# Two-layer modulated transformer with attention, pooling and product-key expert layers

A Trainium2 kernel in raw Bass, and a series of changes to it. Each change is traced through the code, then its result is given.

PE walks the list from `order_of_units()`: class A units alternate between the two `bankA` tensors and class D units between the two `bankD` tensors. `a_full` and `d_full` count units that PE has finished, while `a_free` (raised by ACT) and `d_free` (raised by the vector engine) count units taken out of PSUM, and PE starts unit n only when unit n - 2 is freed. SP streams weight chunks into the two halves of `wch`, reusing a half after the last unit of the chunk two places earlier. `ada` and `adat` units compute the modulation parts in `mod`, to which `modulation` adds a bias before they serve as shifts, scales and gates. Attention, pooling, key routing and the expert sums then update `xT`, and a final norm writes the output.

## The inputs

The reference program's inputs, by name, type and shape:

~~~text
x_prompt: float32 [1, 128, 1024]
x_sample: float32 [1, 512, 1024]
cache_k: float32 [1, 1, 128, 2, 128]
cache_v: float32 [1, 1, 128, 2, 128]
c: float32 [1, 1024]
c_ctx: float32 [1024]
ada_w: float32 [2, 1024, 6144]
ada_b: float32 [2, 6144]
norm_mix_g: float32 [2, 1024]
norm_ffn_g: float32 [2, 1024]
final_norm_g: float32 [1024]
attn_w_qkv: float32 [1, 1024, 1536]
attn_q_norm_g: float32 [1, 128]
attn_k_norm_g: float32 [1, 128]
attn_w_o: float32 [1, 1024, 1024]
pool_w: float32 [1, 4, 256, 256]
pool_scale: float32 [1, 1024]
peer_wq: float32 [2, 1024, 2048]
peer_keys: float32 [2, 8, 2, 128, 128]
peer_u: float32 [2, 16384, 1024]
peer_v: float32 [2, 16384, 1024]
~~~

## The kernel

This version passes the check below. Parts that the changes do not touch are left out, as marked.

~~~python
from contextlib import ExitStack
import numpy as np
import concourse.bass as bass
from concourse import mybir
ALU = mybir.AluOpType
ACT = mybir.ActivationFunctionType
AX = mybir.AxisListType
F32 = mybir.dt.float32
U32 = mybir.dt.uint32
P = 128
D = 1024
K = D // P
DEPTH = 2
TS, TP = 512, 128
T = TS + TP
TILES = T // P
SEGS = ((0, TS), (TS, T))
NH, NKV, HD = 8, 2, 128
KT = (P + TS) // P
SCALE = HD ** -0.5
EPS = 1e-6
WINDOWS = (2, 4, 8, 16)
PH, NKEY, TOPK = 8, 128, 16
HP = 2 * PH
NE = NKEY * NKEY
CH = 512
NADA = 6 * D // CH
NMIX = 2 * D // CH
PAD = 8
PW = PAD + TS + 2 * PAD + TP + PAD
PSEG = ((PAD, PAD + TS), (3 * PAD + TS, 3 * PAD + T))
LOWEST = -3.0e38
RING = 4
ROWS = 8
ITERS = P // ROWS
GROUP = 4
GROUPS = NKEY // GROUP
ST = TS // P
TB = 64
HOT = 4
SLOTS = 4
TILE_ORDER = (TILES - 1,) + tuple(range(ST))
F32R = mybir.dt.float32r
O_C = 0
O_B = O_C + 2 * K
O_G = O_B + DEPTH * 6 * K
O_H = O_G + 5 * K
O_PS = O_H + 2
N_SMALL = O_PS + K
C_ID, C_ONE, C_ROT, C_IO = 0, P, 2 * P, 3 * P
N_CONST = 4 * P
ADA_FIRST = [(0, j) for j in range(NMIX)]
ADA_LATER = [(0, j) for j in range(NMIX, NADA)] + [(1, j) for j in range(NADA)]
def order_of_units():
    def ada(some, i):
        return ([(("ada",) + some[i], "A")] if i < len(some) else []) + ([(("adat",) + some[i - 1], "A")] if i else [])
    o = []
    for i in range(NMIX + 1):
        o += ada(ADA_FIRST, i)
    o += [(("norm", 0), "A")]
    for s in range(NH + NKV + 2):
        if s < NH + NKV:
            o.append((("proj", s), "A"))
        if 1 <= s < NH + NKV + 1:
            o.append((("hsum", s - 1), "A"))
        if s >= 2:
            o.append((("rot", s - 2), "D"))
    o += [(("v", t), "A") for t in range(TILES)]
    n_att = NH * TILES
    for n in range(n_att + 3):
        if n < n_att:
            o.append((("score", n), "A"))
        if n // 2 < len(ADA_LATER):
            o.append((("adat" if n % 2 else "ada",) + ADA_LATER[n // 2], "A"))
        if 2 <= n < n_att + 2:
            o.append((("pt", n - 2), "D"))
        if n >= 3 and (n - 3) % TILES == TILES - 1:
            o.append((("pv", (n - 3) // TILES), "A"))
    o += [(("wo", m), "D") for m in range(K)]
    for L in range(DEPTH):
        if L:
            o += [(("norm", 2), "A")]
            o += [(("pool", m), "D") for m in range(K)]
        o += [(("norm", 2 * L + 1), "A")]
        o += [(("wq", L, c), "A") for c in range(HP)]
        o += [(("htok", L), "A"), (("ob", L), "D")]
    o += [(("norm", 4), "A")]
    return o
def build(nc, ins, outs):
    xT_d, small_d, const_d, trig_d, inv_d, ck_d, cv_d, ada_d, qkv_d, wo_d, pw_d, wq_d, keys_d, u_d, v_d, uT_d = ins
    y_d, nk_d, nv_d = outs
    ORDER = order_of_units()
    A, Dn = {}, {}
    for name, cls in ORDER:
        table = A if cls == "A" else Dn
        table[name] = len(table)
    chunks = [(("ada",) + a, ("ada",) + a) for a in ADA_FIRST]
    chunks += [(("qkv", 0), ("proj", 3)), (("qkv", 1), ("proj", 7)), (("qkv", 2), ("v", TILES - 1))]
    chunks += [(("ada",) + a, ("ada",) + a) for a in ADA_LATER]
    chunks += [(("wo", 0), ("wo", 3)), (("wo", 1), ("wo", 7))]
    chunks += [(("wq", 0, i), ("wq", 0, 4 * i + 3)) for i in range(4)]
    chunks += [(("pool",), ("pool", K - 1))]
    chunks += [(("wq", 1, i), ("wq", 1, 4 * i + 3)) for i in range(4)]
    CN = {c[0]: n for n, c in enumerate(chunks)}
    with ExitStack() as ctx:
        def sb(name, shape, dt=F32, where=None):
            return (where or ctx).enter_context(nc.sbuf_tensor(name, shape, dt))
        def sem(name):
            return ctx.enter_context(nc.semaphore(name))
        bankA = [ctx.enter_context(nc.psum_tensor(f"bankA{i}", [P, 1024], F32)) for i in range(2)]
        bankD = [ctx.enter_context(nc.psum_tensor(f"bankD{i}", [P, 1024], F32)) for i in range(2)]
        gates_d = nc.dram_tensor("gates_scratch", [TS // TB, P, NKEY, TB], F32).ap()
# ... lines 113 to 130 left out
        with ExitStack() as front:
            std = sb("std", [P, T], where=front)
            keys = sb("keys", [P, HP, NKEY], where=front)
            adar = sb("adar", [2, 2, CH], where=front)
            with ExitStack() as att:
                trig = sb("trig", [P, 2, TS], where=att)
# ... lines 137 to 145 left out
                qn = sb("qn", [P, 2, TS], where=att)
                ropes = sb("ropes", [P, 2, TS], where=att)
                smx = sb("smx", [P, 2, 4], where=att)
                with ExitStack() as wide:
                    qT = sb("qT", [P, HP, T], where=wide)
                    wch = sb("wch", [P, 2, K * CH], where=wide)
                    sq = sb("sq", [P, K, T], where=wide)
                with ExitStack() as gb:
                    pickT = sb("pickT", [P, 3, P], where=gb)
                    hot = sb("hot", [P, SLOTS, 2, HOT, P], where=gb)
                    gbuf = sb("gbuf", [P, 2, NKEY, TB], where=gb)
            QT, OT = qT[:, 0:NH, :], qT[:, NH:2 * NH, :]
            PT = sq[:, :, :].rearrange("p k t -> p (k t)").rearrange("p (b j q) -> p b j q", b=2, j=KT)
            with ExitStack() as rt:
                sc = sb("sc", [P, 2, TILES, NKEY], where=rt)
                sc2 = sb("sc2", [P, 2, TILES, NKEY], where=rt)
                cand = sb("cand", [P, TILES, TOPK * TOPK], where=rt)
                cand2 = sb("cand2", [P, TILES, TOPK * TOPK], where=rt)
                mask = sb("mask", [P, 2, TILES, TOPK, TOPK], where=rt)
                top = sb("top", [P, 2, TILES, TOPK], where=rt)
                topi = sb("topi", [P, 2, TILES, TOPK], U32, where=rt)
                topf = sb("topf", [P, 2, TILES, TOPK], where=rt)
                csv = sb("csv", [P, TILES, TOPK], where=rt)
                csi = sb("csi", [P, TILES, TOPK], U32, where=rt)
                pick = sb("pick", [P, 2, TILES * TOPK], U32, where=rt)
# ... lines 171 to 177 left out
        with ExitStack() as dn:
# ... lines 179 to 190 left out
            rows = sb("rows", [P, RING, D], where=dn)
            htok = sb("htok", [P, D], where=dn)
            acc = sb("acc", [P, 2, D], where=dn)
        abank = [bankA[i][:, 0:TS] for i in range(2)]
        obank = [bankD[i // 2][:, 512 * (i % 2):512 * (i % 2) + TS] for i in range(4)]
        small_ready = sem("small_ready")
        in_ready = sem("in_ready")
        att_in = sem("att_in")
        keys_ready = sem("keys_ready")
        inv_ready = sem("inv_ready")
        chunk_ready = [sem(f"chunk_ready{i}") for i in range(2)]
        row_ready = [sem(f"row_ready{i}") for i in range(RING)]
        a_full = sem("a_full")
        a_free = sem("a_free")
        d_full = sem("d_full")
        d_free = sem("d_free")
        cond_ready = sem("cond_ready")
        x_ready = sem("x_ready")
        sq_ready = sem("sq_ready")
        scaled = sem("scaled")
        h_ready = sem("h_ready")
        hsq_ready = sem("hsq_ready")
        qn_ready = sem("qn_ready")
        rope_done = sem("rope_done")
        negmax_ready = sem("negmax_ready")
        prob_ready = sem("prob_ready")
        pooled_ready = sem("pooled_ready")
        sc_full = sem("sc_full")
        sc_copied = sem("sc_copied")
        mask_ready = sem("mask_ready")
# ... lines 221 to 264 left out
        def _(sp):
            def source(name):
                if name[0] == "ada":
                    return ada_d[name[1], name[2]]
                if name[0] == "qkv":
                    return qkv_d[name[1]]
                if name[0] == "wo":
                    return wo_d[name[1]]
                if name[0] == "wq":
                    return wq_d[name[1], name[2]]
                return pw_d
            def store_gates(L):
                for b in range(TS // TB):
                    n = L * (TS // TB) + b
                    sp.wait_ge(g_out, (n + 1) * (TB // HOT) + 2)
                    sp.dma_start(gates_d[b], gbuf[:, b % 2, :, :]).then_inc(stored[b % 2], 16)
            def expert_loads(L):
                def load_u(q, e, slot):
                    sp.wait_ge(ul_ready, q + 1)
                    sp.dma_start(uraw[:, slot, :], uT_d[L, bass.ds(e, 1)].rearrange("o p n -> (o p) n")).then_inc(uraw_ready[slot], 16)
                def group(g, last=False):
                    for c in range(GROUP):
                        e = g * GROUP + c
                        q = e + L * NKEY
                        sp.wait_ge(vl_ready, q + 1)
                        sp.dma_start(vraw[:, c % 2, :], v_d[L, bass.ds(e * P, P), :] if not last
                                     else v_d[L, e * P:(e + 1) * P, :]).then_inc(vraw_ready[c % 2], 16)
                        if c % 2 == 0:
                            s2 = c // 2
                            sp.wait_ge(wm_ready, q + 2)
                            src = gates_d[:, :, bass.ds(e, 2), :] if not last else gates_d[:, :, e:e + 2, :]
                            sp.dma_start(gp[:, s2, :, :, :].rearrange("p b i t -> p b (i t)"),
                                         src.rearrange("b p i t -> p b (i t)")).then_inc(gp_ready[s2], 16)
                        if not (last and c >= 2):
                            load_u(q + 2, e + 2, c % 2)
                sp.wait_ge(dense_begun, L + 1)
                load_u(L * NKEY, 0, 0)
                load_u(L * NKEY + 1, 1, 1)
                with sp.Fori(0, GROUPS - 1) as g:
                    group(g)
                group(GROUPS - 1, last=True)
            for i in range(2):
                sp.sem_inc(stored[i], 16)
            sp.dma_start(small[:, :], small_d).then_inc(small_ready, 16)
            for n, (name, last) in enumerate(chunks):
                if n >= 2 and name not in (("pool",), ("wq", 1, 0)):
                    u = chunks[n - 2][1]
                    if u in A:
                        sp.wait_ge(a_full, A[u] + 1)
                    else:
                        sp.wait_ge(d_full, Dn[u] + 1)
                src = source(name)
                sp.dma_start(wch[:, n % 2, 0:src.shape[1]], src).then_inc(chunk_ready[n % 2], 16)
                if n == 0:
                    sp.dma_start(const[:, :], const_d).then_inc(in_ready, 16)
                    sp.dma_start(xT[:, :, :], xT_d).then_inc(in_ready, 16)
                    sp.dma_start(trig[:, :, :], trig_d).then_inc(att_in, 16)
                    sp.dma_start(kA[:, :, 0:P], ck_d).then_inc(att_in, 16)
                    sp.dma_start(vA[:, 0, :], cv_d).then_inc(att_in, 16)
                    sp.dma_start(keys[:, :, :], keys_d[0]).then_inc(keys_ready, 16)
                if name == ("wo", 1):
                    sp.wait_ge(rope_done, NH + NKV)
                    sp.dma_start(nk_d, kP[:, :, :]).then_inc(out_done, 16)
                    sp.wait_ge(a_free, A[("v", TILES - 1)] + 1)
                    sp.dma_start(nv_d, vP[:, :]).then_inc(out_done, 16)
                if name == ("wq", 0, 3) or name == ("wq", 1, 3):
                    L = name[1]
                    store_gates(L)
                    expert_loads(L)
                    if L == 0:
                        sp.wait_ge(d_full, Dn[("ob", 0)] + 1)
                        sp.dma_start(keys[:, :, :], keys_d[1]).then_inc(keys_ready, 16)
                        sp.dma_start(inv[:, :, :], inv_d).then_inc(inv_ready, 16)
            for k in range(K):
                sp.wait_ge(y_ready, k + 1)
                sp.dma_start(y_d[:, k, :], hT[:, k, :]).then_inc(out_done, 16)
            sp.wait_ge(out_done, (2 + K) * 16)
        @block.gpsimd
        def _(pool):
            pool.sem_inc(hotg_ready, 1)
            for L in range(DEPTH):
                with pool.Fori(0, PH) as h:
                    pool.wait_ge(mask_ready, h + (L * PH + 1))
                    pool.sem_inc(pool_passed, 1)
                    for c in range(2):
                        last = pool.tensor_tensor(
                            mask[:, c, :, :, :], mask[:, c, :, :, :],
                            topf[:, c, :, :].unsqueeze(2).to_broadcast([P, TILES, TOPK, TOPK]), ALU.mult)
                    last.then_inc(mask_scaled, 1)
                    pool.wait_ge(mask_scaled, h + (L * PH + 1))
# ... lines 355 to 359 left out
                with pool.Fori(1, TILES) as i:
                    pool.wait_ge(pickT_ready, i + L * ST)
                    pool.sem_inc(pool_passed, 1)
                    with pool.Fori(0, P // HOT // SLOTS) as k:
                        for b in range(SLOTS):
                            pool.wait_ge(hot_ready, (i - 1 + L * ST) * (P // HOT) + k * SLOTS + (b + 1))
                            pool.sem_inc(pool_passed, 1)
                            t0 = k * SLOTS * HOT + b * HOT
# ... lines 368 to 390 left out
        def _(act):
# ... lines 392 to 394 left out
            def scores(L, c):
                n = L * HP + c
                if n >= 2:
                    act.wait_ge(sc_used, n // 2)
                act.wait_ge(sc_full, n + 1)
                act.copy(sc[:, c % 2, :, :], bankD[c % 2][:, 0:T].rearrange("p (t n) -> p t n", n=NKEY)
                         ).then_inc(sc_copied, 1)
# ... lines 402 to 415 left out
            def experts(L):
                def split_u(q, b):
                    act.wait_ge(a_done, q + 1)
                    act.sem_inc(act_passed, 1)
                    act.wait_ge(uraw_ready[b], q * 8 + (16 - 8 * b))
                    act.copy(uh[:, b, :], uraw[:, b, :]).then_inc(uh_ready, 1)
                def group(g, last=False):
                    for c in range(GROUP):
                        q = g * GROUP + (c + L * NKEY)
                        act.wait_ge(out_full, g * K + (L * GROUPS * K + 1))
                        act.sem_inc(act_passed, 1)
                        act.wait_ge(vraw_ready[c % 2], q * 8 + (16 - 8 * (c % 2)))
                        act.copy(vh[:, c, :], vraw[:, c % 2, :]).then_inc(vh_ready, 1)
                        act.wait_ge(wl_ready, q + 1)
                        act.sem_inc(act_passed, 1)
                        act.wait_ge(a_done, q + 3)
                        act.activation(wt[:, c % 2, :], abank[c % 2], ACT.Gelu).then_inc(gelu_ready, 1)
                        act.wait_ge(wm_ready, q + 5)
                        act.copy(wh[:, c, :], wt[:, c % 2, :]).then_inc(wh_ready, 1)
                        if not (last and c >= 2):
                            split_u(q + 2, c % 2)
                split_u(L * NKEY, 0)
                split_u(L * NKEY + 1, 1)
                with act.Fori(0, ITERS) as g:
                    group(g)
                act.wait_ge(u_done, L + 1)
                act.activation(actg[:, :], aval[:, :], ACT.Gelu).then_inc(gelu_done, 1)
                with act.Fori(ITERS, GROUPS - 1) as g:
                    group(g)
                group(GROUPS - 1, last=True)
            act.sem_inc(gelu_ready, 2)
            act.sem_inc(g_out, 2)
            for name, cls in ORDER:
# ... lines 449 to 453 left out
                if kind == "norm":
# ... lines 455 to 458 left out
                    for k in range(K):
                        if i in (1, 3):
                            act.wait_ge(d_free, Dn[("wo", k) if i == 1 else ("pool", k | 1)] + 1)
                        elif i:
                            act.wait_ge(x_ready, (i // 2 - 1) * K + k + 1)
                        act.activation(sq[:, k, :], xT[:, k, :], ACT.Square).then_inc(sq_ready, 1)
                    act.wait_ge(a_full, n + 1)
                    act.activation(std[:, :], bank[:, 0:T], ACT.Sqrt, bias=epsb[:, 0:1],
                                   scale=1.0 / D).then_inc(a_free, 1)
                    if i < 4:
                        L, half = divmod(i, 2)
# ... lines 470 to 482 left out
                if kind == "htok":
                    scores(name[1], HP - 1)
                    route_copies(name[1])
                    act.wait_ge(dense_begun, name[1] + 1)
                act.wait_ge(a_full, n + 1)
                if kind == "ada":
                    act.copy(adar[:, name[2] % 2, :], bank[0:2, 0:CH]).then_inc(a_free, 1)
                elif kind == "adat":
                    L, j = name[1:]
                    act.copy(mod[:, L, j // 2, 4 * (j % 2):4 * (j % 2) + 4, :],
                             bank[:, 0:8].rearrange("p (m c) -> p m c", c=2)).then_inc(a_free, 1)
                elif kind == "proj":
                    b = name[1] % 2
                    act.activation(hsq[:, b, :], bank[:, 0:T], ACT.Square).then_inc(hsq_ready, 1)
                    act.copy(qraw[:, b, :], bank[:, 0:T]).then_inc(a_free, 1)
                elif kind == "hsum":
                    act.activation(hstd[:, name[1] % 2, :], bank[:, 0:T], ACT.Sqrt, bias=epsb[:, 0:1],
                                   scale=1.0 / HD).then_inc(a_free, 1)
                elif kind == "v":
                    dst = vA[:, 1 + name[1], :] if name[1] < TILES - 1 else vP[:, :]
                    act.copy(dst, bank[:, 0:NKV * HD]).then_inc(a_free, 1)
                elif kind == "score":
                    b = name[1] % 2
                    w = KT * P if name[1] % TILES < TILES - 1 else P
                    act.activation(prob[:, b, 0:w], bank[:, 0:w], ACT.Exp, bias=smx[:, b, 1:2],
                                   scale=SCALE, accum_out=smx[:, b, 2:3]).then_inc(a_free, 1)
                elif kind == "pv":
                    act.copy(OT[:, name[1], :], bank[:, 0:T]).then_inc(a_free, 1)
                elif kind == "wq":
                    act.copy(qT[:, name[2], :], bank[:, 0:T]).then_inc(a_free, 1)
                    if name[2]:
                        scores(name[1], name[2] - 1)
                elif kind == "htok":
                    act.copy(htok[:, :], bank[:, :]).then_inc(a_free, 1)
                    experts(name[1])
        @block.vector
        def _(v):
            steps = [0]
            def then(ins):
                steps[0] += 1
                ins.then_inc(step, 1)
                v.wait_ge(step, steps[0])
            def modulation(L, j0, j1, norms):
                bias = small[:, O_B + L * 6 * K:O_B + (L + 1) * 6 * K].rearrange("p (j k) -> p j k", j=6)
                v.wait_ge(a_free, A[("adat", L, j1 * D // CH - 1)] + 1)
                then(v.tensor_tensor(mod[:, L, j0:j1, :, :], mod[:, L, j0:j1, :, :],
                                     bias[:, j0:j1].unsqueeze(3).to_broadcast([P, j1 - j0, K, 2]), ALU.add))
                for n in norms:
                    g0 = O_G + (2 * L + n) * K
                    then(v.scalar_tensor_tensor(out=amod[:, L, n, :, :], in0=mod[:, L, 3 * n + 1, :, :], scalar=1.0,
                                                in1=small[:, g0:g0 + K].unsqueeze(2).to_broadcast([P, K, 2]),
                                                op0=ALU.add, op1=ALU.mult))
                if L == 1:
                    then(v.tensor_tensor(mod[:, L, 2, :, :], mod[:, L, 2, :, :],
                                         small[:, O_PS:O_PS + K].unsqueeze(2).to_broadcast([P, K, 2]), ALU.mult))
            def norm(i):
                L, n = divmod(i, 2)
                v.wait_ge(a_free, A[("norm", i)] + 1)
                then(v.reciprocal(std[:, :], std[:, :]))
                for k in range(K):
                    for c, (a, b) in enumerate(((0, T),) if i == 4 else SEGS):
                        gain = small[:, O_G + 4 * K + k:O_G + 4 * K + k + 1] if i == 4 else amod[:, L, n, k, c:c + 1]
                        last = v.scalar_tensor_tensor(out=hT[:, k, a:b], in0=xT[:, k, a:b], scalar=gain,
                                                      in1=std[:, a:b], op0=ALU.mult, op1=ALU.mult)
                    last.then_inc(y_ready if i == 4 else scaled, 1)
            def update(name, m, gate_of, ra=0, segs=SEGS):
                n = Dn[name]
                v.wait_ge(d_full, n + 1)
                for a, b in segs:
                    c = 0 if a < TS else 1
                    last = v.scalar_tensor_tensor(out=xT[:, m, a:b], in0=bankD[n % 2][:, a:b],
                                                  scalar=mod[:, gate_of[0], gate_of[1], m, c:c + 1],
                                                  in1=xT[:, m, a:b], op0=ALU.mult, op1=ALU.add)
                last.then_inc(d_free, 1)
            def attention():
                v.wait_ge(att_in, 48)
                def head_norm(s):
                    b = s % 2
                    v.wait_ge(a_free, A[("hsum", s)] + 1)
                    then(v.reciprocal(hstd[:, b, :], hstd[:, b, :]))
                    g = small[:, O_H + (s >= NH):O_H + (s >= NH) + 1]
# ... lines 564 to 584 left out
                def row_max(n):
                    w = KT * P if n % TILES < TILES - 1 else P
                    u = A[("score", n)]
                    if n >= 2:
                        v.wait_ge(prob_ready, n - 1)
                    v.wait_ge(a_full, u + 1)
                    then(v.tensor_reduce(smx[:, n % 2, 0:1], bankA[u % 2][:, 0:w], AX.X, ALU.max))
                    v.tensor_scalar(smx[:, n % 2, 1:2], smx[:, n % 2, 0:1], -SCALE, None, ALU.mult
                                    ).then_inc(negmax_ready, 1)
                def normalise(n):
                    w = KT * P if n % TILES < TILES - 1 else P
                    v.wait_ge(a_free, A[("score", n)] + 1)
                    then(v.reciprocal(smx[:, n % 2, 3:4], smx[:, n % 2, 2:3]))
                    v.tensor_scalar(prob[:, n % 2, 0:w], prob[:, n % 2, 0:w], smx[:, n % 2, 3:4], None, ALU.mult
                                    ).then_inc(prob_ready, 1)
                def keep_transposed(n):
                    h, t = divmod(n, TILES)
                    u = Dn[("pt", n)]
                    if t == 0 and h >= 2:
                        v.wait_ge(a_full, A[("pv", h - 2)] + 1)
                    v.wait_ge(d_full, u + 1)
                    if t < TILES - 1:
                        v.tensor_copy(PT[:, h % 2, :, t * P:(t + 1) * P],
                                      bankD[u % 2][:, 0:KT * P].rearrange("p (j q) -> p j q", q=P)).then_inc(d_free, 1)
                    else:
                        v.tensor_copy(PTp[:, h % 2, :], bankD[u % 2][:, 0:P]).then_inc(d_free, 1)
                for n in range(NH * TILES + 2):
                    if n < NH * TILES:
                        row_max(n)
                    if 1 <= n <= NH * TILES:
                        normalise(n - 1)
                    if n >= 2:
                        keep_transposed(n - 2)
                modulation(0, 2, 6, (1,))
                for m in range(K):
                    update(("wo", m), m, (0, 2))
            def pooling():
                v.wait_ge(inv_ready, 16)
                v.wait_ge(h_ready, 3 * K)
                then(v.memset(pad[:, :, :, :], 0.0))
                for j, win in enumerate(WINDOWS):
                    h2 = hT[:, 2 * j:2 * j + 2, :]
                    for c, (a, b) in enumerate(SEGS):
                        last = v.tensor_copy(pad[:, 0, :, PSEG[c][0]:PSEG[c][1]], h2[:, :, a:b])
                    then(last)
                    s, w, src = 1, PW, 0
                    while s < win:
                        w -= s
                        dst = 1 if src != 1 else 2
                        then(v.tensor_tensor(pad[:, dst, :, 0:w], pad[:, src, :, 0:w], pad[:, src, :, s:s + w], ALU.add))
                        s, src = 2 * s, dst
                    for c, (a, b) in enumerate(SEGS):
                        p0 = PSEG[c][0] - win // 2
                        last = v.tensor_tensor(sq[:, 2 * j:2 * j + 2, a:b], pad[:, src, :, p0:p0 + b - a],
                                               inv[:, j, a:b].unsqueeze(1).to_broadcast([P, 2, b - a]), ALU.mult)
                    then(last)
                    v.tensor_tensor(sq[:, 2 * j:2 * j + 2, :], sq[:, 2 * j:2 * j + 2, :], h2, ALU.subtract
                                    ).then_inc(pooled_ready, 1)
                for m in range(K):
                    update(("pool", m), m, (1, 2))
            def routing(L):
# ... lines 646 to 657 left out
                def head(h, first=False):
                    done = [0]
                    def then_h(ins):
                        done[0] += 1
                        ins.then_inc(step, 1)
                        v.wait_ge(step, h * per_head + (base + done[0]))
                        v.sem_inc(dve_passed, 1)
                    sets = [(c, t) for c in range(2) for t in range(TILES)]
                    v.wait_ge(sc_copied, h * 2 + (L * HP + 2))
                    v.sem_inc(dve_passed, 1)
                    for c, t in sets:
# ... lines 669 to 722 left out
                steps[0] += per_head * PH
                then(key_numbers(PH - 1))
                g3 = gt[:, :, :].rearrange("p t (h k) -> p (t h) k", k=TOPK)
                then(v.tensor_copy(gsum[:, :], g3[:, :, 0]))
                v.tensor_tensor(g3, g3, gsum[:, :].unsqueeze(2).to_broadcast([P, TILES * PH, TOPK]), ALU.subtract
                                ).then_inc(gexp_in, 1)
                v.wait_ge(gexp_out, L + 1)
                then(v.tensor_reduce(gsum[:, :], g3, AX.X, ALU.add))
                then(v.reciprocal(gsum[:, :], gsum[:, :]))
                v.tensor_tensor(g3, g3, gsum[:, :].unsqueeze(2).to_broadcast([P, TILES * PH, TOPK]), ALU.mult
                                ).then_inc(routed, 1)
                v.wait_ge(routed, L + 1)
                v.tensor_copy(gate[:, :], gt[:, TILES - 1, :])
                i1, i2 = i12[:, TILES - 1, 0, :], i12[:, TILES - 1, 1, :]
                then(v.tensor_scalar(i1, i1, float(L * NKEY), None, ALU.add))
                v.scalar_tensor_tensor(out=idx[:, :], in0=i1, scalar=float(NKEY), in1=i2,
                                       op0=ALU.mult, op1=ALU.add).then_inc(idx_ready, 1)
                with v.Fori(1, TILES) as i:
                    v.wait_ge(pickT_full, i + L * ST)
                    v.sem_inc(dve_passed, 1)
                    v.wait_ge(hotg_ready, (i - 1 + L * ST) * (P // HOT) + 1)
                    v.tensor_copy(pickT[:, :, :], bankD[0][:, 0:3 * P].rearrange("p (j t) -> p j t", j=3)
                                  ).then_inc(pickT_ready, 1)
                    v.wait_ge(pickT_ready, i + L * ST)
                    v.sem_inc(dve_passed, 1)
                    with v.Fori(0, P // HOT // SLOTS) as k:
                        for b in range(SLOTS):
                            n = (i - 1 + L * ST) * (P // HOT) + k * SLOTS + b
                            t0 = k * SLOTS * HOT + b * HOT
                            v.wait_ge(g_full, n + 1)
                            v.sem_inc(dve_passed, 1)
                            v.tensor_tensor(
                                hot[:, b, :, :, :],
                                pickT[:, 0:2, bass.ds(t0, HOT)].unsqueeze(3).to_broadcast([P, 2, HOT, P]),
                                iota.unsqueeze(1).unsqueeze(1).to_broadcast([P, 2, HOT, P]), ALU.is_equal
                            ).then_inc(hot_ready, 1)
                    v.wait_ge(hot_ready, (i + L * ST) * (P // HOT))
                    v.sem_inc(dve_passed, 1)
            def experts(L):
                def split_u(q, b):
                    v.wait_ge(uh_ready, q + 1)
                    v.tensor_tensor(ul[:, b, :], uraw[:, b, :], uh[:, b, :].bitcast(F32), ALU.subtract
                                    ).then_inc(ul_ready, 1)
                def u_row(g, r):
                    n = (g + L * 2 * ITERS) * (ROWS // RING) + r // RING
                    v.wait_ge(row_ready[r % RING], n * 16 + 16)
                    v.tensor_tensor_reduce(out=rows[:, r % RING, :], in0=rows[:, r % RING, :], in1=htok[:, :],
                                           scale=1.0, scalar=0.0, op0=ALU.mult, op1=ALU.add,
                                           accum_out=a8[:, r:r + 1]).then_inc(rows_free, 1)
                def v_row(g, r):
                    it = g - ITERS + (L * 2 + 1) * ITERS
                    v.wait_ge(row_ready[r % RING], (it * (ROWS // RING) + r // RING) * 16 + 16)
                    v.wait_ge(rows_free, it * ROWS + (RING + r - 1))
                    v.scalar_tensor_tensor(out=acc[:, r % 2, :], in0=rows[:, r % RING, :], scalar=a8[:, r:r + 1],
                                           in1=acc[:, r % 2, :], op0=ALU.mult, op1=ALU.add).then_inc(rows_free, 1)
                def group(g, row, last=False):
                    for c in range(GROUP):
                        q = g * GROUP + (c + L * NKEY)
                        v.wait_ge(gelu_ready, q + 3)
                        v.wait_ge(gp_ready[c // 2], (g + L * GROUPS) * 16 + 16)
                        w3 = wt[:, c % 2, :].rearrange("p (b t) -> p b t", t=TB)
                        v.tensor_tensor(w3, w3, gp[:, c // 2, :, c % 2, :], ALU.mult).then_inc(wm_ready, 1)
                        v.wait_ge(vh_ready, q + 1)
                        v.tensor_tensor(vl[:, c, :], vraw[:, c % 2, :], vh[:, c, :].bitcast(F32), ALU.subtract
                                        ).then_inc(vl_ready, 1)
                        v.wait_ge(wh_ready, q + 1)
                        v.tensor_tensor(wl[:, c, :], wt[:, c % 2, :], wh[:, c, :].bitcast(F32), ALU.subtract
                                        ).then_inc(wl_ready, 1)
                        if not (last and c >= 2):
                            split_u(q + 2, c % 2)
                    for m in range(K):
                        row(g, m)
                        r = g * K + (m + L * GROUPS * K)
                        v.wait_ge(acc_done, r + 1)
                        v.wait_ge(out_full, r + 2)
                        v.tensor_tensor(hT[:, m, 0:TS], obank[m % 4], hT[:, m, 0:TS], ALU.add).then_inc(acc_done, 1)
# ... lines 799 to 801 left out
                v.memset(hT[:, :, 0:TS], 0.0)
                v.wait_ge(g_out, (L + 1) * ST * (P // HOT) + 2)
                for i in range(2):
                    v.wait_ge(stored[i], 16 * ((L + 1) * ST + 1))
                v.sem_inc(dense_begun, 1)
                then(v.memset(acc[:, :, :], 0.0))
                v.wait_ge(a_free, A[("htok", L)] + 1)
                split_u(L * NKEY, 0)
                split_u(L * NKEY + 1, 1)
# ... lines 811 to 846 left out
                v.wait_ge(x_ready, (L + 1) * K)
            then(v.memset(epsb[:, :], EPS))
            v.sem_inc(rows_free, RING)
            v.sem_inc(ul_ready, 2)
            v.sem_inc(vl_ready, 2)
            v.sem_inc(wl_ready, 2)
            v.sem_inc(wm_ready, 4)
            v.sem_inc(acc_done, K)
            v.wait_ge(small_ready, 16)
            v.wait_ge(in_ready, 32)
            modulation(0, 0, 2, (0,))
            norm(0)
            attention()
            modulation(1, 0, 6, (0, 1))
            norm(1)
            routing(0)
            experts(0)
            norm(2)
            pooling()
            norm(3)
            routing(1)
            experts(1)
            norm(4)
        @block.tensor
        def _(pe):
            def chunk(name, cols=CH):
                n = CN[name]
                pe.wait_ge(chunk_ready[n % 2], 16 * (n // 2 + 1))
                return wch[:, n % 2, :].rearrange("p (k n) -> p k n", n=cols)
            def scores(L, c):
                if c == 0:
                    pe.wait_ge(d_free, Dn[("wo", K - 1) if L == 0 else ("pool", K - 1)] + 1)
                    pe.wait_ge(keys_ready, 16 * (L + 1))
                n = L * HP + c
                if n >= 2:
                    pe.wait_ge(sc_copied, n - 1)
                pe.wait_ge(a_free, A[("wq", L, c)] + 1)
                for t in range(TILES):
                    last = pe.matmul(bankD[c % 2][:, t * P:(t + 1) * P], qT[:, c, t * P:(t + 1) * P], keys[:, c, :],
                                     start=True, stop=True)
                last.then_inc(sc_full, 1)
            def gates(L):
                pe.wait_ge(routed, L + 1)
                pe.wait_ge(sc_copied, HP * (L + 1))
                for i in range(1, TILES):
                    t = TILE_ORDER[i]
# ... lines 893 to 897 left out
                    with pe.Fori(0, P // HOT // SLOTS) as k:
                        for b in range(SLOTS):
# ... lines 900 to 906 left out
                            last.then_inc(g_full, 1)
                pe.wait_ge(g_out, (L + 1) * ST * (P // HOT) + 2)
            def experts(L):
                def group(g):
                    for c in range(GROUP):
                        q = g * GROUP + (c + L * NKEY)
                        pe.wait_ge(gelu_ready, q + 1)
                        pe.wait_ge(ul_ready, q + 3)
                        bank = abank[c % 2]
                        for k in range(K):
                            hi, lo = uh[:, c % 2, k * P:(k + 1) * P], ul[:, c % 2, k * P:(k + 1) * P]
                            pe.matmul(bank, hi, hh[:, k, :], start=k == 0, stop=False)
                            pe.matmul(bank, hi, hl[:, k, :], start=False, stop=False)
                            last = pe.matmul(bank, lo, hh[:, k, :], start=False, stop=k == K - 1)
                        last.then_inc(a_done, 1)
                    def out(m, chunks):
                        for c in chunks:
                            hi, lo = vh[:, c, m * P:(m + 1) * P], vl[:, c, m * P:(m + 1) * P]
                            pe.matmul(obank[m % 4], hi, wh[:, c, :], start=c == 0, stop=False)
                            pe.matmul(obank[m % 4], hi, wl[:, c, :], start=False, stop=False)
                            last = pe.matmul(obank[m % 4], lo, wh[:, c, :], start=False, stop=c == GROUP - 1)
                        return last
                    q = g * GROUP + L * NKEY
                    r = g * K + L * GROUPS * K
                    pe.wait_ge(wl_ready, q + (GROUP - 1 + 2))
                    pe.wait_ge(vl_ready, q + (GROUP - 1 + 2))
                    for m in range(2):
                        pe.wait_ge(acc_done, r + (m + 1 + K - 4))
                        out(m, range(GROUP - 1))
                    pe.wait_ge(wl_ready, q + (GROUP + 2))
                    pe.wait_ge(vl_ready, q + (GROUP + 2))
                    for m in range(2):
                        out(m, (GROUP - 1,)).then_inc(out_full, 1)
                    for m in range(2, K):
                        pe.wait_ge(acc_done, r + (m + 1 + K - 4))
                        last = out(m, range(GROUP))
                        if m < K - 1:
                            last.then_inc(out_full, 1)
                    last.then_inc(out_full, 1)
                pe.wait_ge(h_split, L + 1)
                pe.wait_ge(split_h, L + 1)
                with pe.Fori(0, GROUPS) as g:
                    group(g)
                pe.wait_ge(acc_done, (L + 1) * GROUPS * K + K)
# ... lines 951 to 953 left out
            for name, cls in ORDER:
                kind = name[0]
                n = (A if cls == "A" else Dn)[name]
                bank = (bankA if cls == "A" else bankD)[n % 2]
                full = a_full if cls == "A" else d_full
                if kind == "htok":
                    scores(name[1], HP - 1)
                    gates(name[1])
                if kind == "ob":
                    experts(name[1])
                if n >= 2:
                    pe.wait_ge(a_free if cls == "A" else d_free, n - 1)
                if kind == "ada":
                    L, j = name[1:]
                    if j == 0 and L == 0:
                        pe.wait_ge(cond_ready, 1)
                    w = chunk(name)
                    for k in range(K):
                        last = pe.matmul(bank[0:2, 0:CH], cs[:, k, :], w[:, k, :], start=k == 0, stop=k == K - 1)
                elif kind == "adat":
                    pe.wait_ge(a_free, A[("ada",) + name[1:]] + 1)
                    pe.wait_ge(in_ready, 32)
                    for m in range(CH // P):
                        last = pe.transpose(bank[:, 2 * m:2 * m + 2], adar[:, name[2] % 2, m * P:(m + 1) * P],
                                            ident[0:2, 0:2])
                elif kind == "norm":
                    pe.wait_ge(in_ready, 32)
                    for k in range(K):
                        pe.wait_ge(sq_ready, name[1] * K + k + 1)
                        for a, b in SEGS:
                            last = pe.matmul(bank[:, a:b], ones, sq[:, k, a:b], start=k == 0, stop=k == K - 1)
                elif kind in ("proj", "wq"):
                    c = name[-1]
                    w = chunk(("qkv", c // 4) if kind == "proj" else ("wq", name[1], c // 4))
                    for k in range(K):
                        if c == 0:
# ... lines 990 to 1022 left out
                elif kind == "pv":
                    h = name[1]
                    kv = h // (NH // NKV)
                    pe.wait_ge(d_free, Dn[("pt", h * TILES + TILES - 1)] + 1)
                    pe.wait_ge(a_free, A[("v", TILES - 1)] + 1)
                    for j in range(KT):
                        pe.matmul(bank[:, 0:TS], vA[:, j, kv * HD:(kv + 1) * HD], PT[:, h % 2, j, :],
                                  start=j == 0, stop=j == KT - 1)
                    last = pe.matmul(bank[:, TS:T], vP[:, kv * HD:(kv + 1) * HD], PTp[:, h % 2, :], start=True, stop=True)
                elif kind == "wo":
                    m = name[1]
                    pe.wait_ge(a_free, A[("pv", NH - 1)] + 1)
                    w = chunk(("wo", m // 4))
                    for h in range(NH):
# ... lines 1037 to 1081 left out
def kernel(x_prompt, x_sample, cache_k, cache_v, c, c_ctx, ada_w, ada_b, norm_mix_g, norm_ffn_g,
# ... lines 1083 to 1112 left out
    in_aps = [nc.dram_tensor("in_" + n, a.shape, F32, kind="ExternalInput").ap() for n, a in ins.items()]
    out_aps = [nc.dram_tensor("out_" + n, s, F32, kind="ExternalOutput").ap() for n, s in outs.items()]
# ... lines 1115 to 1121 left out
~~~

## The check

Each version is built for the chip and then run in the instruction-level simulator with its race detector on. The run must end, and the outputs must be finite and agree with the reference within bounds. A version can fail by a data race (a PSUM bank conflict among them), a semaphore race, a deadlock, NaN or inf, wrong values, a read of memory that it has not written, or a refusal by the build. The simulator fills memory that was never written with NaN and refuses most reads of bytes that still belong to an earlier tile.

## Change 1, to the kernel above

~~~diff
--- before.py
+++ after.py
@@ -50,7 +50,8 @@
 C_ID, C_ONE, C_ROT, C_IO = 0, P, 2 * P, 3 * P
 N_CONST = 4 * P
 ADA_FIRST = [(0, j) for j in range(NMIX)]
-ADA_LATER = [(0, j) for j in range(NMIX, NADA)] + [(1, j) for j in range(NADA)]
+ADA_MID = [(0, j) for j in range(NMIX, 5 * D // CH)]
+ADA_LATER = [(0, j) for j in range(5 * D // CH, NADA)] + [(1, j) for j in range(NADA)]
 def order_of_units():
     def ada(some, i):
         return ([(("ada",) + some[i], "A")] if i < len(some) else []) + ([(("adat",) + some[i - 1], "A")] if i else [])
@@ -70,8 +71,8 @@
     for n in range(n_att + 3):
         if n < n_att:
             o.append((("score", n), "A"))
-        if n // 2 < len(ADA_LATER):
-            o.append((("adat" if n % 2 else "ada",) + ADA_LATER[n // 2], "A"))
+        if n % 6 < 2 and n // 6 < len(ADA_MID):
+            o.append((("adat" if n % 6 else "ada",) + ADA_MID[n // 6], "A"))
         if 2 <= n < n_att + 2:
             o.append((("pt", n - 2), "D"))
         if n >= 3 and (n - 3) % TILES == TILES - 1:
@@ -82,7 +83,10 @@
             o += [(("norm", 2), "A")]
             o += [(("pool", m), "D") for m in range(K)]
         o += [(("norm", 2 * L + 1), "A")]
-        o += [(("wq", L, c), "A") for c in range(HP)]
+        for c in range(HP):
+            o.append((("wq", L, c), "A"))
+            if L == 0 and c:
+                o += ada(ADA_LATER, c - 1)
         o += [(("htok", L), "A"), (("ob", L), "D")]
     o += [(("norm", 4), "A")]
     return o
@@ -96,7 +100,7 @@
         table[name] = len(table)
     chunks = [(("ada",) + a, ("ada",) + a) for a in ADA_FIRST]
     chunks += [(("qkv", 0), ("proj", 3)), (("qkv", 1), ("proj", 7)), (("qkv", 2), ("v", TILES - 1))]
-    chunks += [(("ada",) + a, ("ada",) + a) for a in ADA_LATER]
+    chunks += [(("ada",) + a, ("ada",) + a) for a in ADA_MID]
     chunks += [(("wo", 0), ("wo", 3)), (("wo", 1), ("wo", 7))]
     chunks += [(("wq", 0, i), ("wq", 0, 4 * i + 3)) for i in range(4)]
     chunks += [(("pool",), ("pool", K - 1))]
@@ -155,6 +159,7 @@
                     hot = sb("hot", [P, SLOTS, 2, HOT, P], where=gb)
                     gbuf = sb("gbuf", [P, 2, NKEY, TB], where=gb)
             QT, OT = qT[:, 0:NH, :], qT[:, NH:2 * NH, :]
+            adaw = sq[:, :, :].rearrange("p k t -> p (k t)")[:, 0:K * CH]
             PT = sq[:, :, :].rearrange("p k t -> p (k t)").rearrange("p (b j q) -> p b j q", b=2, j=KT)
             with ExitStack() as rt:
                 sc = sb("sc", [P, 2, TILES, NKEY], where=rt)
@@ -204,6 +209,7 @@
         a_free = sem("a_free")
         d_full = sem("d_full")
         d_free = sem("d_free")
+        adaw_ready = sem("adaw_ready")
         cond_ready = sem("cond_ready")
         x_ready = sem("x_ready")
         sq_ready = sem("sq_ready")
@@ -303,10 +309,19 @@
                 with sp.Fori(0, GROUPS - 1) as g:
                     group(g)
                 group(GROUPS - 1, last=True)
+            def load_later(i0, i1):
+                for i in range(i0, i1):
+                    sp.wait_ge(a_full, A[("ada",) + ADA_LATER[i - 1] if i else ("norm", 1)] + 1)
+                    L, j = ADA_LATER[i]
+                    sp.dma_start(adaw, ada_d[L, j]).then_inc(adaw_ready, 16)
             for i in range(2):
                 sp.sem_inc(stored[i], 16)
             sp.dma_start(small[:, :], small_d).then_inc(small_ready, 16)
             for n, (name, last) in enumerate(chunks):
+                if name == ("wq", 0, 2):
+                    load_later(0, 4)
+                if name == ("wq", 0, 3):
+                    load_later(4, 8)
                 if n >= 2 and name not in (("pool",), ("wq", 1, 0)):
                     u = chunks[n - 2][1]
                     if u in A:
@@ -329,6 +344,8 @@
                     sp.dma_start(nv_d, vP[:, :]).then_inc(out_done, 16)
                 if name == ("wq", 0, 3) or name == ("wq", 1, 3):
                     L = name[1]
+                    if L == 0:
+                        load_later(8, len(ADA_LATER))
                     store_gates(L)
                     expert_loads(L)
                     if L == 0:
@@ -857,9 +874,10 @@
             modulation(0, 0, 2, (0,))
             norm(0)
             attention()
-            modulation(1, 0, 6, (0, 1))
             norm(1)
             routing(0)
+            modulation(0, 5, 6, ())
+            modulation(1, 0, 6, (0, 1))
             experts(0)
             norm(2)
             pooling()
@@ -967,7 +985,11 @@
                     L, j = name[1:]
                     if j == 0 and L == 0:
                         pe.wait_ge(cond_ready, 1)
-                    w = chunk(name)
+                    if (L, j) in ADA_LATER:
+                        pe.wait_ge(adaw_ready, 16 * (ADA_LATER.index((L, j)) + 1))
+                        w = adaw.rearrange("p (k n) -> p k n", n=CH)
+                    else:
+                        w = chunk(name)
                     for k in range(K):
                         last = pe.matmul(bank[0:2, 0:CH], cs[:, k, :], w[:, k, :], start=k == 0, stop=k == K - 1)
                 elif kind == "adat":
~~~

The change moves fourteen `ada` units into layer 0's `wq` sequence with weights in `adaw`, a view of `sq`, and adds or moves `modulation` calls after `routing(0)`. Two things are to be checked: whether the `load_later` calls, placed before the chunk wait, wait only on units whose weights are issued, and whether the `a_free` wait in `modulation(0, 2, 6, (1,))` names a unit reachable before the `wo` updates.

`load_later(0, 4)` runs before the chunk wait of `("wq", 0, 2)`. Its waits name `("norm", 1)` and the `ada` units 97, 99 and 102, which lie behind at most `("wq", 0, 3)`, unit 101, and so, of the `wq` chunks, need only `("wq", 0, 0)`. The next four lie behind `("wq", 0, 7)` at most, chunk 1. All these chunks are issued earlier, so this place closes.

`modulation(0, 2, 6, (1,))` still stands in `attention`, before the loop of `wo` updates. Its wait is `A[("adat", 0, 11)] + 1`, and that unit has moved to index 103, behind `("norm", 1)` at 94. With units 0 to 93 freed, `a_free` stops at 94.

For unit 94, ACT waits for `d_free` to pass `Dn[("wo", 0)]`, which is 10 + 40 = 50. That increment comes from `update(("wo", m), m, (0, 2))`, which the vector engine issues after the blocked wait. Vector waits for unit 103, which waits for unit 94, which waits for vector. The second bias on part 5 from `modulation(0, 5, 6, ())` would also be wrong, but lies beyond this stall.

Verdict: it deadlocks.

Result: the version deadlocked.

~~~text
DeadlockException: Deadlock detected!
simulate(): machine quiescent with 19 timeline(s) still parked — deadlock:
  core 0 I-1317: parked on SemWait { wait: SyncWait { sync_type: semaphore, id: 114, ant_name: Some("d_free"), wait_mode: sem_ge_imm, wait_value: Some(51), wait_reg: None }, receive_overhead_ns: 8 }
  core 0 I-1319: parked on DeviceAcquire { device: Engine { engine: Activation, component: WAIT_STAGE }, role: OTHER, parts: DeviceParts { mask: 65535, mode: 0 } }
  core 0 I-1321: parked on DeviceAcquire { device: Engine { engine: Activation, component: WAIT_STAGE }, role: OTHER, parts: DeviceParts { mask: 65535, mode: 0 } }
  core 0 I-1323: parked on DeviceAcquire { device: Engine { engine: Activation, component: WAIT_STAGE }, role: OTHER, parts: DeviceParts { mask: 65535, mode: 0 } }
[cut]
~~~

## Change 2, to the kernel above

~~~diff
--- before.py
+++ after.py
@@ -50,7 +50,8 @@
 C_ID, C_ONE, C_ROT, C_IO = 0, P, 2 * P, 3 * P
 N_CONST = 4 * P
 ADA_FIRST = [(0, j) for j in range(NMIX)]
-ADA_LATER = [(0, j) for j in range(NMIX, NADA)] + [(1, j) for j in range(NADA)]
+ADA_MID = [(0, j) for j in range(NMIX, 5 * D // CH)]
+ADA_LATER = [(0, j) for j in range(5 * D // CH, NADA)] + [(1, j) for j in range(NADA)]
 def order_of_units():
     def ada(some, i):
         return ([(("ada",) + some[i], "A")] if i < len(some) else []) + ([(("adat",) + some[i - 1], "A")] if i else [])
@@ -70,8 +71,8 @@
     for n in range(n_att + 3):
         if n < n_att:
             o.append((("score", n), "A"))
-        if n // 2 < len(ADA_LATER):
-            o.append((("adat" if n % 2 else "ada",) + ADA_LATER[n // 2], "A"))
+        if n % 6 < 2 and n // 6 < len(ADA_MID):
+            o.append((("adat" if n % 6 else "ada",) + ADA_MID[n // 6], "A"))
         if 2 <= n < n_att + 2:
             o.append((("pt", n - 2), "D"))
         if n >= 3 and (n - 3) % TILES == TILES - 1:
@@ -82,7 +83,10 @@
             o += [(("norm", 2), "A")]
             o += [(("pool", m), "D") for m in range(K)]
         o += [(("norm", 2 * L + 1), "A")]
-        o += [(("wq", L, c), "A") for c in range(HP)]
+        for c in range(HP):
+            o.append((("wq", L, c), "A"))
+            if L == 0 and c:
+                o += ada(ADA_LATER, c - 1)
         o += [(("htok", L), "A"), (("ob", L), "D")]
     o += [(("norm", 4), "A")]
     return o
@@ -96,7 +100,7 @@
         table[name] = len(table)
     chunks = [(("ada",) + a, ("ada",) + a) for a in ADA_FIRST]
     chunks += [(("qkv", 0), ("proj", 3)), (("qkv", 1), ("proj", 7)), (("qkv", 2), ("v", TILES - 1))]
-    chunks += [(("ada",) + a, ("ada",) + a) for a in ADA_LATER]
+    chunks += [(("ada",) + a, ("ada",) + a) for a in ADA_MID]
     chunks += [(("wo", 0), ("wo", 3)), (("wo", 1), ("wo", 7))]
     chunks += [(("wq", 0, i), ("wq", 0, 4 * i + 3)) for i in range(4)]
     chunks += [(("pool",), ("pool", K - 1))]
@@ -155,6 +159,7 @@
                     hot = sb("hot", [P, SLOTS, 2, HOT, P], where=gb)
                     gbuf = sb("gbuf", [P, 2, NKEY, TB], where=gb)
             QT, OT = qT[:, 0:NH, :], qT[:, NH:2 * NH, :]
+            adaw = sq[:, :, :].rearrange("p k t -> p (k t)")[:, 0:K * CH]
             PT = sq[:, :, :].rearrange("p k t -> p (k t)").rearrange("p (b j q) -> p b j q", b=2, j=KT)
             with ExitStack() as rt:
                 sc = sb("sc", [P, 2, TILES, NKEY], where=rt)
@@ -204,6 +209,7 @@
         a_free = sem("a_free")
         d_full = sem("d_full")
         d_free = sem("d_free")
+        adaw_ready = sem("adaw_ready")
         cond_ready = sem("cond_ready")
         x_ready = sem("x_ready")
         sq_ready = sem("sq_ready")
@@ -303,10 +309,19 @@
                 with sp.Fori(0, GROUPS - 1) as g:
                     group(g)
                 group(GROUPS - 1, last=True)
+            def load_later(i0, i1):
+                for i in range(i0, i1):
+                    sp.wait_ge(a_full, A[("ada",) + ADA_LATER[i - 1] if i else ("norm", 1)] + 1)
+                    L, j = ADA_LATER[i]
+                    sp.dma_start(adaw, ada_d[L, j]).then_inc(adaw_ready, 16)
             for i in range(2):
                 sp.sem_inc(stored[i], 16)
             sp.dma_start(small[:, :], small_d).then_inc(small_ready, 16)
             for n, (name, last) in enumerate(chunks):
+                if name == ("wq", 0, 2):
+                    load_later(0, 4)
+                if name == ("wq", 0, 3):
+                    load_later(4, 8)
                 if n >= 2 and name not in (("pool",), ("wq", 1, 0)):
                     u = chunks[n - 2][1]
                     if u in A:
@@ -329,6 +344,8 @@
                     sp.dma_start(nv_d, vP[:, :]).then_inc(out_done, 16)
                 if name == ("wq", 0, 3) or name == ("wq", 1, 3):
                     L = name[1]
+                    if L == 0:
+                        load_later(8, len(ADA_LATER))
                     store_gates(L)
                     expert_loads(L)
                     if L == 0:
@@ -615,7 +632,7 @@
                         normalise(n - 1)
                     if n >= 2:
                         keep_transposed(n - 2)
-                modulation(0, 2, 6, (1,))
+                modulation(0, 2, 5, (1,))
                 for m in range(K):
                     update(("wo", m), m, (0, 2))
             def pooling():
@@ -857,9 +874,10 @@
             modulation(0, 0, 2, (0,))
             norm(0)
             attention()
-            modulation(1, 0, 6, (0, 1))
             norm(1)
             routing(0)
+            modulation(0, 5, 6, ())
+            modulation(1, 0, 6, (0, 1))
             experts(0)
             norm(2)
             pooling()
@@ -967,7 +985,11 @@
                     L, j = name[1:]
                     if j == 0 and L == 0:
                         pe.wait_ge(cond_ready, 1)
-                    w = chunk(name)
+                    if (L, j) in ADA_LATER:
+                        pe.wait_ge(adaw_ready, 16 * (ADA_LATER.index((L, j)) + 1))
+                        w = adaw[:, :].rearrange("p (k n) -> p k n", n=CH)
+                    else:
+                        w = chunk(name)
                     for k in range(K):
                         last = pe.matmul(bank[0:2, 0:CH], cs[:, k, :], w[:, k, :], start=k == 0, stop=k == K - 1)
                 elif kind == "adat":
~~~

The change moves fourteen `ada` units into layer 0's `wq` sequence with weights in `adaw`, a view of `sq`, and splits and moves their `modulation` calls. Two things are to be checked: whether the `load_later` calls, placed before the chunk wait, wait only on units whose weights SP has issued, and whether each part of `mod` has its bias added exactly once before its first use.

`("norm", 1)` is class A unit 94 and `("wq", 0, 0)` is 95. Before the chunk wait of `("wq", 0, 2)`, the four loads wait for units 94, 97, 99 and 102, behind `("wq", 0, 3)` at 101 and so on chunk 0. Before that of `("wq", 0, 3)`, loads 4 to 7 wait for units 105, 108, 111 and 114, behind `("wq", 0, 7)` at 113, chunk 1. Loads 8 to 13 follow the issue of chunk 3 and wait up to unit 132, behind `("wq", 0, 13)`. Each load is issued only after the previous `ada` matmuls have finished with `adaw`, and the first only after unit 94 has read the squares in `sq`. The last reader of `adaw`, unit 135, precedes PE's call of `gates`, whose results fill `gbuf`, which lies over part of `sq`.

For layer 0 the calls cover parts 0 and 1, then 2 to 4, then 5; for layer 1 one call covers 0 to 5. No part appears twice. `modulation(0, 2, 5, (1,))` waits for `("adat", 0, 9)`, the last `ADA_MID` unit, inside the attention loop, and supplies part 2 to the `wo` updates and part 4 to `amod`. The two later calls precede `experts(0)` and `norm(2)`, and wait for `("adat", 0, 11)` and `("adat", 1, 11)`.

Verdict: it passes the check.

Result: the version passed the check.

## Change 3, on top of change 2

~~~diff
--- before.py
+++ after.py
@@ -328,6 +328,10 @@
                         sp.wait_ge(a_full, A[u] + 1)
                     else:
                         sp.wait_ge(d_full, Dn[u] + 1)
+                if name == ("wq", 0, 2):
+                    load_later(0, 4)
+                if name == ("wq", 0, 3):
+                    load_later(4, 8)
                 src = source(name)
                 sp.dma_start(wch[:, n % 2, 0:src.shape[1]], src).then_inc(chunk_ready[n % 2], 16)
                 if n == 0:
@@ -987,7 +991,7 @@
                         pe.wait_ge(cond_ready, 1)
                     if (L, j) in ADA_LATER:
                         pe.wait_ge(adaw_ready, 16 * (ADA_LATER.index((L, j)) + 1))
-                        w = adaw[:, :].rearrange("p (k n) -> p k n", n=CH)
+                        w = adaw.rearrange("p (k n) -> p k n", n=CH)
                     else:
                         w = chunk(name)
                     for k in range(K):
~~~

The change adds `load_later(0, 4)` and `load_later(4, 8)` after the chunk wait for `("wq", 0, 2)` and `("wq", 0, 3)`, and rearranges `adaw` without the slice. Two things are to be checked: whether each `adaw_ready` count that PE waits for means that unit's weights are in `adaw`, and whether no DMA writes `adaw` while an `ada` matmul still has to read it.

Each load adds 16 to `adaw_ready`, and the `ada` unit at place i of `ADA_LATER` waits for `16 * (i + 1)`. The version it starts from already calls `load_later(0, 4)` above the chunk wait, and this diff calls it again below. The second pass raises the count from 64 to 128 with the weights of places 0 to 3, so the wait for 80 at place 4 can be met by a repeat of `(0, 10)`. That count no longer names its weights, but a race comes earlier.

Load 3 of the first pass, `(1, 1)`, is issued at `a_full` 103. SP then passes the chunk wait for 102, already met, and, before the `wch` load, starts the repeat of load 0, whose wait is `("norm", 1)`, 95, also met. Nothing there waits for load 3's completion, which brings `adaw_ready` to 64; the 103 implies only 48, which place 2's unit waited for.

Both DMAs write the same 4096 columns of `sq`. The Trainium skill's DMA page says that sharing a queue does not order two DMAs; only the completion semaphore does. Place 3's matmuls, unit 105, can read either set of weights.

Verdict: it fails with a data race.

Result: the version failed with a data race.

~~~text
RaceCondition: Single-core race (core 0)
WRITE(sq) without proper synchronization with prior op WRITE(sq) that updates adaw_ready to 64, but this WRITE only waited on adaw_ready >= 48. Both are SDMA packets (numbered per (queue, engine) ring, over the whole run, in the order their producers registered them): prior is packets on HWDGE queue of SP (qSPDynamicHW) engines 0,1,2,3,4,5,6,7,8,9,10,11,12,13,14,15 (#29 on engine 0); current is packets on HWDGE queue of SP (qSPDynamicHW) engines 0,1,2,3,4,5,6,7,8,9,10,11,12,13,14,15 (#30 on engine 0): same ring (engine 0), but no packet from #29 up to (not including) #30 carries DMB or WB, and [cut]
[cut]
~~~
